# A change to a kernel

A Trainium2 kernel in raw Bass. Each change is traced through the code before it is run; then its result is given, and at the end why.

## The inputs

From the reference program:

~~~python
D_MODEL = 1024
BATCH = 1
SEQ = 256
DEPTH = 2
CHUNK = 64
D_MIX = 1024
RWKV_HEADS = 6
RWKV_HEAD_DIM = 64
RWKV_WIDTH = 384
DECAY_LORA = 64
ICLR_LORA = 64
GATE_LORA = 128
RWKV_IN = 1408
RWKV_GN_EPS = 64e-5
S5_GROUPS = 16
S5_GROUP_CH = 16
S5_WIDTH = 256
S5_STATE = 64
S5_MIN_STEP = 1e-3
S5_MAX_STEP = 1e-1
ATTN_HEADS = 6
ATTN_HEAD_DIM = 64
ATTN_WIDTH = 384
LEFT_CHUNKS = 8
BAND_CHUNKS = 9
BAND = 576
MAX_REL = 128
N_IN = 2816
D_FF = 2816
N_EXPERTS = 8
TOP_K = 2
N_DENSE_LAYERS = (DEPTH + 1) // 2
N_MOE_LAYERS = DEPTH // 2
RMS_EPS = 1e-6
kernel_name = 'hybrid_chunk_streaming_block'
~~~

The reference program's inputs, by name, type and shape:

~~~text
x: float32 [1, 256, 1024]
norm_mix_pre: float32 [2, 1024]
norm_mix_post: float32 [2, 1024]
norm_ffn_pre: float32 [2, 1024]
norm_ffn_post: float32 [2, 1024]
w_in: float32 [2, 1024, 2816]
w_out: float32 [2, 1024, 1024]
rwkv_mu: float32 [2, 1408]
rwkv_w0: float32 [2, 384]
rwkv_w_up: float32 [2, 64, 384]
rwkv_a0: float32 [2, 384]
rwkv_a_up: float32 [2, 64, 384]
rwkv_g_up: float32 [2, 128, 384]
rwkv_k_k: float32 [2, 384]
rwkv_k_a: float32 [2, 384]
rwkv_r_k: float32 [2, 6, 64]
rwkv_ln_w: float32 [2, 384]
rwkv_ln_b: float32 [2, 384]
s5_a_re: float32 [2, 16, 64]
s5_a_im: float32 [2, 16, 64]
s5_log_step: float32 [2, 16]
s5_b_re: float32 [2, 16, 64, 16]
s5_b_im: float32 [2, 16, 64, 16]
s5_c_re: float32 [2, 16, 16, 64]
s5_c_im: float32 [2, 16, 16, 64]
s5_d: float32 [2, 16, 16]
s5_w_glu: float32 [2, 256, 256]
s5_b_glu: float32 [2, 256]
s5_norm: float32 [2, 256]
attn_rel_bias: float32 [2, 6, 257]
attn_norm: float32 [2, 384]
ffn_w_gate: float32 [1, 1024, 2816]
ffn_w_up: float32 [1, 1024, 2816]
ffn_w_down: float32 [1, 2816, 1024]
moe_router: float32 [1, 1024, 8]
moe_w_gate: float32 [1, 8, 1024, 2816]
moe_w_up: float32 [1, 8, 1024, 2816]
moe_w_down: float32 [1, 8, 2816, 1024]
~~~

## The kernel

This version passes the check below. Parts that the changes do not touch are left out, as marked.

~~~python
from contextlib import ExitStack
import numpy as np
import concourse.bass as bass
from concourse import mybir
F32 = mybir.dt.float32
F32R = mybir.dt.float32r
ALU = mybir.AluOpType
ACT = mybir.ActivationFunctionType
AX = mybir.AxisListType
P = 128
D = 1024
S = 256
NT = S // P
KD = D // P
LAYERS = 2
EXPERTS = 8
MORE = 3
COLUMNS = EXPERTS + MORE + 1
F = 2816
FC = 256
CHUNKS = F // FC
WIN = 2816
WT = WIN // P
UNIT = 2048
IN_ORDER = [11, 12, 13, 14, 15, 16, 17, 18, 19, 20, 21, 9, 10, 3, 4, 5, 0, 1, 2, 6, 7, 8]
UNITS = 7
USES = []
# ... lines 28 to 30 left out
NUSES = len(USES)
SPLIT_PLACE = [0, 1, 2, 3] * 3 + [0, 1, 2] * 3 + [0, 1, 2, 3] * 3
AHEAD = 4
assert NUSES == len(SPLIT_PLACE) == 33
EPS = 1e-6
GN_EPS = 64e-5
NEG_HALF_EXP = -0.6065306597126334
TWO_PI = 6.283185307179586
TWO_PI_HI = 6.28125
TWO_PI_LO = TWO_PI - TWO_PI_HI
ROUND = 12582912.0
GELU_C = 0.7978845608028654
COLS = {}
# ... lines 44 to 49 left out
NCOL = _at
LEVELS = 7
CONST = {}
# ... lines 53 to 57 left out
NCONST = _at
def constants():
    i = np.arange(P)
    s, t = i[:, None], i[None, :]
    strict, incl = (s < t), (s <= t)
    level = [((s // (2 * m)) == (t // (2 * m))) & (s % (2 * m) < m) & (t % (2 * m) >= m)
             for m in (1 << np.arange(LEVELS))]
    scan = np.ones((P, S))
    scan[:, ::P] = 0
    parts = [np.eye(P), np.ones((P, P)), (s // 64) == (t // 64), strict, incl, *level, scan,
             np.broadcast_to(i, (P, P))]
    return np.concatenate([np.asarray(a, np.float32) for a in parts], axis=1)
ARENA = {}
def _place(start, items):
    at = start
    for name, n in items:
        ARENA[name] = (at, n)
        at += n
    return at
RING_END = UNITS * UNIT
# ... lines 78 to 81 left out
SCRATCH = _end
# ... lines 83 to 85 left out
MIX_END = SCRATCH + 18432
assert _end <= MIX_END
ARENA_END = _place(MIX_END, [("natural", 2304), ("bonus", 768), ("g", 768)])
# ... lines 89 to 105 left out
SMALL = {}
# ... lines 107 to 115 left out
    def __init__(self):
        self.at = {}
        self.per = {}
        self.final = False
class Engine:
    def __init__(self, name, sems, steps):
        self.name, self.sems, self.steps = name, sems, steps
        self.count, self.part, self.i, self.start = 0, "before", None, 0
    def step(self, name=None):
        self.count += 1
        if name is not None:
            self.steps.at[name] = (self.name, self.count, self.part)
        return self.sems[self.name], 1
    def enter(self, i):
        self.part, self.i, self.start = "loop", i, self.count
    def leave(self, total):
        self.steps.per[self.name] = self.count - self.start
        self.part, self.i, self.count = "after", total, self.start
    def value(self, engine, value, part, back=0):
        if part != "before":
            value = value + self.steps.per.get(engine, 1) * (self.i - back)
        return self.sems[engine], value
    def last(self):
        part = self.part
        if part != "before" and self.count == self.start:
            part = "loop"
        return self.value(self.name, self.count, part)
    def at(self, name, back=0):
        if name not in self.steps.at and self.steps.final:
            raise KeyError(name)
        engine, value, part = self.steps.at.get(name, ("pe", 1 << 12, "before"))
        return self.value(engine, value, part, back)
def build(nc, steps, io):
    ctx = ExitStack()
    with ctx:
        arena = ctx.enter_context(nc.sbuf_tensor("arena", [P, SCRATCH], F32))
        with nc.sbuf_tensor("scratch", [P, ARENA_END - SCRATCH], F32) as scratch:
            pass
        split = ctx.enter_context(nc.sbuf_tensor("split", [P, 4, 2, UNIT], F32R))
        hTr = ctx.enter_context(nc.sbuf_tensor("hTr", [P, 2, KD, S], F32R))
        actTr = ctx.enter_context(nc.sbuf_tensor("actTr", [P, 2, 2, 2, P], F32R))
        ps = ctx.enter_context(nc.psum_tensor("ps", [P, 8, 512], F32))
        sems = {n: ctx.enter_context(nc.semaphore(f"{n}_done")) for n in ("pe", "act", "dve", "pool")}
        unit_filled = [ctx.enter_context(nc.semaphore(f"unit_filled{i}")) for i in range(UNITS)]
        x_loaded = ctx.enter_context(nc.semaphore("x_loaded"))
        const_loaded = ctx.enter_context(nc.semaphore("const_loaded"))
        params_loaded = ctx.enter_context(nc.semaphore("params_loaded"))
        bias_loaded = ctx.enter_context(nc.semaphore("bias_loaded"))
        gain_loaded = ctx.enter_context(nc.semaphore("gain_loaded"))
        router_loaded = ctx.enter_context(nc.semaphore("router_loaded"))
        out_stored = ctx.enter_context(nc.semaphore("out_stored"))
        def V(name, *dims):
            at, n = ARENA[name]
            size = int(np.prod(dims)) if dims else n
            a = arena[:, at:at + size] if at < SCRATCH else scratch[:, at - SCRATCH:at - SCRATCH + size]
            if len(dims) > 1:
                names = "abcd"[:len(dims)]
                a = a.rearrange(f"p ({' '.join(names)}) -> p {' '.join(names)}", **dict(zip(names, dims)))
            return a
        def C(name):
            at, n = CONST[name]
            return V("const")[:, at:at + n]
        def col(name, i=None):
            at, n = COLS[name]
            c = V("cols")
            return c[:, at:at + n] if i is None else c[:, at + i:at + i + 1]
        def sm(name, i=None, n=1):
            at, k = SMALL[name]
            s = V("small")
            return s[:, at:at + k] if i is None else s[:, at + i:at + i + n]
        def unit(i):
            return arena[:, i * UNIT:(i + 1) * UNIT]
        x, hT, hn = V("x", NT, D), V("hT", KD, S), V("hn", NT, D)
        ident, ones, ones_head = C("ident"), C("ones"), C("ones_head")
        E = V("E", 2, 8, S)
        pT, pm = V("pT", 11, 257), V("pm", 11, S)
        AR = V("AR", 3, NT, 2, P)
        kh, bh = V("kh", 3, S), V("bh", 3, S)
        natural = V("natural", 3, NT, 384)
        MAT = V("MAT", 12, 4, P)
# ... lines 196 to 198 left out
        def bc(a, n):
            return a.unsqueeze(2).to_broadcast([P, a.shape[1], n])
# ... lines 201 to 207 left out
        for L in range(LAYERS):
# ... lines 209 to 213 left out
        def place(kind, L, g):
            return number[(kind, L, g)] % UNITS
        def filled(kind, L, g):
            k = number[(kind, L, g)]
            return unit_filled[k % UNITS], 16 * (k // UNITS + 1)
        def filled_of_pass(k, i):
            per_pass = len(range(k % UNITS, NUSES, UNITS))
            return unit_filled[k % UNITS], 16 * (len(statics) // UNITS + k // UNITS + 1) + i * (16 * per_pass)
        def before(k, places):
            same = [q for q in range(NUSES) if places[q] == places[k]]
            earlier = [q for q in same if q < k]
            return (earlier[-1], 0) if earlier else (same[-1], 1)
        turn_before = {USES.index((max(j - 1, 0), 2)) if j else USES.index((2, 0)): j for j in range(CHUNKS)}
        LAST_GATE_UP = USES.index((CHUNKS - 1, 1))
        TURN_GATED, GATHER = 4, 8
        GATED_TURNED = USES.index((TURN_GATED + 1, 0))
# ... lines 230 to 240 left out
            def params(L):
                for k, name in enumerate(["cols", "b_blk", "c_blk", "w_glu", "lora", "g_up"]):
                    sp.dma_start(V(name), io[name][L]).then_inc(params_loaded, 16)
# ... lines 244 to 272 left out
            def rest(expert):
                for k in range(UNITS, NUSES):
                    sp.wait_ge(*en.at(f"moe split {k - UNITS}", back=2 if k - UNITS < AHEAD else 1))
                    sp.dma_start(unit(k % UNITS), io["moe"][expert * NUSES + k]).then_inc(unit_filled[k % UNITS], 16)
# ... lines 277 to 292 left out
        def _(t):
            pe = Engine("pe", sems, steps)
            def mm(out, lhsT, rhs, start=True, stop=True, **kw):
                return nc.tensor.matmul(out, lhsT, rhs, start=start, stop=stop, **kw)
            reader = {}
            def take(banks, by):
                for b in banks:
                    for r in reader.get(b, ()):
                        t.wait_ge(*pe.at(r))
                    reader[b] = (by,) if isinstance(by, str) else tuple(by)
            def hidden(L, which):
                for c in range(KD):
                    take([c], f"{L} {which} hT low {c}" if (L, which) == (0, "ffn") else f"{L} {which} hT {c}")
                    for n in range(NT):
                        t.wait_ge(*pe.at(f"{L} {which} hn {n}"))
                        last = nc.tensor.transpose(ps[:, c, n * P:(n + 1) * P], hn[:, n, c * P:(c + 1) * P], ident)
                    last.then_inc(*pe.step(f"{L} {which} hT psum {c}"))
# ... lines 310 to 312 left out
                def same(p):
                    return (p - 2, 0) if p >= 2 else (parts - 1 - (parts - 1 - p) % 2, 1)
# ... lines 315 to 362 left out
            def gather(tag):
                for b in range(2):
                    for c in range(4 * b, 4 * b + 4):
                        for n in range(NT):
                            last = mm(ps[:, 6 + b, (c % 4) * P:(c % 4 + 1) * P], hn[:, n, c * P:(c + 1) * P],
                                      disp[:, n, :], start=(n == 0), stop=(n == NT - 1))
                    last.then_inc(*pe.step(f"{tag} gathered {b}"))
            def scatter(tag):
                t.wait_ge(*pe.at("moe y taken", back=1))
                t.wait_ge(*pe.at("moe hTe 1", back=1))
                for q in range(4):
                    n, h = q // 2, q % 2
                    mm(ps[:, 4 + q, :], gatedT[:, n, :], y_sb[:, h * 512:(h + 1) * 512]
                       ).then_inc(*pe.step(f"{tag} scattered {q}"))
            def experts():
                t.wait_ge(*pe.at("disp built"))
                gather("first")
                t.wait_ge(*pe.at("first hT low"))
                t.wait_ge(*pe.at(f"first split {AHEAD - 1}"))
                t.wait_ge(*pe.at("no outputs"))
                total = t.value_load(passes[:, 16:17], min_val=EXPERTS, max_val=EXPERTS + MORE)
# ... lines 384 to 386 left out
                    def after(i):
                        if i == 0:
                            scatter("moe")
                        if i == TURN_GATED:
                            t.wait_ge(*pe.at("moe summed 3"))
                            for n in range(NT):
                                last = nc.tensor.transpose(ps[:, 6, n * P:(n + 1) * P], gated[:, n, :], ident)
                            last.then_inc(*pe.step("moe gated turned"))
                        if i == GATHER:
                            t.wait_ge(*pe.at("moe disp built"))
                            t.wait_ge(*pe.at("moe gatedT"))
                            gather("moe")
# ... lines 399 to 401 left out
            def win_tile(L, f):
                k = IN_ORDER.index(f)
                t.wait_ge(*filled("win", L, k // 2))
                return unit(place("win", L, k // 2))[:, (k % 2) * D:(k % 2 + 1) * D].rearrange("p (c m) -> p c m", c=KD)
            def project(L, f, bank):
                if f == 11:
                    for c in range(KD):
                        t.wait_ge(*pe.at(f"{L} mix hT {c}"))
                w = win_tile(L, f)
                take([bank], f"{L} proj {f}")
                for c in range(KD):
                    last = mm(ps[:, bank, 0:S], w[:, c, :], hT[:, c, :], start=(c == 0), stop=(c == KD - 1))
                last.then_inc(*pe.step(f"{L} proj psum {f}"))
                steps.at[f"win {L} {IN_ORDER.index(f) // 2} read"] = ("pe", pe.count, pe.part)
            def scores(L, n):
                keys = (n + 1) * P
                if n == 0:
                    for f in range(13, 19):
                        t.wait_ge(*pe.at(f"{L} proj {f}"))
                take(range(6), f"{L} scores {n} out")
                for h in range(6):
                    r, q = slice(64 * (h // 3), 64 * (h // 3) + 64), h % 3
                    last = mm(ps[:, h, 0:keys], qkT[r, q, n * P:(n + 1) * P], qkT[r, 3 + q, 0:keys])
                last.then_inc(*pe.step(f"{L} scores {n}"))
            def probs_turned(L, n, banks):
                t.wait_ge(*pe.at(f"{L} probs {n}"))
                sprob = V("s", 6, (n + 1) * P)
                for k, m in enumerate(banks):
                    take([m], f"{L} PT {n} {m}")
                    blocks = [(h, jb) for h in range(6) for jb in range(n + 1)][4 * k:4 * k + 4]
                    for i, (h, jb) in enumerate(blocks):
                        last = nc.tensor.transpose(ps[:, m, i * P:(i + 1) * P], sprob[:, h, jb * P:(jb + 1) * P],
                                                   ident)
                    last.then_inc(*pe.step(f"{L} PT psum {n} {m}"))
            def attended(L, n, banks):
                PT = V("PT", 3, 4, P)
                take([1], f"{L} o {n}")
                for n2 in range(n + 1):
                    t.wait_ge(*pe.at(f"{L} vA {n2}"))
                for m in banks:
                    t.wait_ge(*pe.at(f"{L} PT {n} {m}"))
                for h in range(6):
                    head = 2 * (h % 3) + h // 3
                    for jb in range(n + 1):
                        i = h * (n + 1) + jb
                        last = mm(ps[:, 1, head * 64:head * 64 + 64], PT[:, i // 4, i % 4, :],
                                  vA[:, jb, head * 64:head * 64 + 64], start=(jb == 0), stop=(jb == n))
                last.then_inc(*pe.step(f"{L} o psum {n}"))
            def out_turned(L, n, bank):
                t.wait_ge(*pe.at(f"{L} o normed {n}"))
                take([bank], f"{L} oT {n}")
                aO = V("aO", 2, 384)
                for q in range(3):
                    last = nc.tensor.transpose(ps[:, bank, q * P:(q + 1) * P], aO[:, n, q * P:(q + 1) * P], ident)
                last.then_inc(*pe.step(f"{L} oT psum {n}"))
            def s5_in(L, H):
                b_blk = V("b_blk", 2, 2, P)
                t.wait_ge(*pe.at(f"{L} proj {11 + H}"))
                take([4, 5, 6, 7], f"{L} bu {H} read")
                for i in range(4):
                    r = slice(32 * i, 32 * i + 32)
                    for ri in range(2):
                        last = mm(ps[:, 4 + i, ri * S:(ri + 1) * S], b_blk[r, H, ri, :], uT[r, H, :],
                                  start=True, stop=True, tile_position=(32 * i, 0))
                last.then_inc(*pe.step(f"{L} bu {H}"))
            def s5_out(L, H):
                c_blk = V("c_blk", 2, 8, 32)
                t.wait_ge(*pe.at(f"{L} s5 x {H}"))
                t.wait_ge(*pe.at(f"{L} c scaled"))
                take([H], f"{L} y0 {H}")
                for i in range(4):
                    for ri, xx in enumerate((V("z0", 4, S), V("z2", 4, S))):
                        last = mm(ps[32 * i:32 * i + 32, H, 0:S], c_blk[:, ri, 4 * H + i, :], xx[:, i, :],
                                  start=(ri == 0), stop=(ri == 1))
                last.then_inc(*pe.step(f"{L} y psum {H}"))
            t.wait_ge(const_loaded, 16)
            for L in range(LAYERS):
# ... lines 479 to 495 left out
                probs_turned(L, 0, [6, 7])
                scores(L, 1)
                project(L, 3, 6)
                attended(L, 0, [6, 7])
                s5_in(L, 0)
                project(L, 4, 0)
                probs_turned(L, 1, [2, 3, 0])
                project(L, 5, 2)
                attended(L, 1, [2, 3, 0])
                project(L, 0, 3)
                s5_in(L, 1)
                project(L, 1, 3)
                project(L, 2, 2)
                s5_out(L, 0)
                project(L, 6, 3)
                project(L, 7, 2)
                project(L, 8, 3)
                out_turned(L, 0, 3)
                out_turned(L, 1, 2)
                s5_out(L, 1)
                lora, g_up = V("lora"), V("g_up")
                t.wait_ge(*pe.at(f"{L} w_lo tanh"))
                t.wait_ge(*pe.at(f"{L} shifted 9"))
                for q in range(3):
                    take([q], f"{L} decay {q}")
                    mm(ps[:, q, 0:S], lora[0:64, q * P:(q + 1) * P], pm[0:64, 9, :]).then_inc(*pe.step(f"{L} decay psum {q}"))
                for q in range(3):
                    take([3 + q], f"{L} rate {q}")
                    mm(ps[:, 3 + q, 0:S], lora[64:128, q * P:(q + 1) * P], pm[64:128, 9, :]).then_inc(*pe.step(f"{L} rate psum {q}"))
                t.wait_ge(*pe.at(f"{L} g_lo sigmoid"))
                take([6, 7], f"{L} g")
# ... lines 527 to 542 left out
                mm(ps[:, 0, :], ones_head, sq[:, 0:512])
                mm(ps[:, 1, 0:256], ones_head, sq[:, 512:768]).then_inc(*pe.step(f"{L} kk sum"))
                t.wait_ge(*pe.at(f"{L} s5 squared"))
                take([3], f"{L} s5 var")
# ... lines 547 to 553 left out
                mm(ps[:, 2, :], ones_head, sq[:, 0:512])
                mm(ps[:, 3, 0:256], ones_head, sq[:, 512:768]).then_inc(*pe.step(f"{L} rk sum"))
                for k, (src, step) in enumerate([(bh, "bh"), (kh, "kh"), (pm[:, 6:9, :], "shifted 8")]):
                    t.wait_ge(*pe.at(f"{L} {step}"))
# ... lines 558 to 574 left out
                def six(out_bank, lhs, rhs, step):
                    for h in range(6):
                        last = mm(ps[:, out_bank + h // 4, (h % 4) * P:(h % 4 + 1) * P], lhs(h), rhs(h),
                                  start=True, stop=True)
                    last.then_inc(*pe.step(step))
# ... lines 580 to 690 left out
        def _(a):
            act = Engine("act", sems, steps)
            fn = nc.scalar.activation
            def rms(L, which):
                if L == 0 and which == "mix":
                    a.wait_ge(x_loaded, 16)
                for n in range(NT):
                    if not (L == 0 and which == "mix"):
                        a.wait_ge(*act.at(f"{L} x ready {which} {n}"))
                    a.wait_ge(*act.last())
                    fn(V("act")[:, 0:D], x[:, n, :], ACT.Square, accum_out=sm("ss", n)).then_inc(*act.step(f"{L} {which} ss {n}"))
                a.wait_ge(*act.at(f"{L} {which} ss mean"))
                a.wait_ge(*act.last())
                fn(sm("sq"), sm("v"), ACT.Sqrt).then_inc(*act.step(f"{L} {which} root"))
                for c in range(KD):
                    a.wait_ge(*act.at(f"{L} {which} hT psum {c}"))
                    a.wait_ge(*act.last())
                    fn(hTr[:, 0, c, :] if (L, which) == (0, "ffn") else hT[:, c, :], ps[:, c, 0:S], ACT.Copy,
                                scale=col("mix_pre" if which == "mix" else "ffn_pre", c)).then_inc(*act.step(f"{L} {which} hT {c}"))
            def high(tag, name, k, i=None):
                if tag == "moe":
# ... lines 712 to 724 left out
            def ffn(tag, tiles, i=None):
# ... lines 726 to 728 left out
                for k in range(NUSES):
# ... lines 730 to 756 left out
                    for u in splits_after[k]:
                        if u < NUSES:
                            high(tag, tag, u, i)
                        elif loop:
                            high(tag, tag, u - NUSES, i + 1)
            def projected(L, f, bank):
                a.wait_ge(*act.at(f"{L} proj psum {f}"))
                dst = pT[:, f, 1:257] if f < 11 else uT[:, f - 11, :] if f < 13 else qkT[:, f - 13, :]
                fn(dst, ps[:, bank, 0:S], ACT.Copy).then_inc(*act.step(f"{L} proj {f}"))
            def softmax(L, n):
                sprob = V("s", 6, (n + 1) * P)
                a.wait_ge(*act.at(f"{L} max {n}"))
                for h in range(6):
                    fn(sprob[:, h, :], sprob[:, h, :], ACT.Exp, bias=sm("rmax", 6 * n + h),
                       accum_out=sm("rsum", 6 * n + h)).then_inc(*act.step(f"{L} probs {n}" if h == 5 else None))
            def probs_turned(L, n, banks):
                PT = V("PT", 3, 4, P)
                if n:
                    a.wait_ge(*act.at(f"{L} o psum 0"))
                for k, m in enumerate(banks):
                    a.wait_ge(*act.at(f"{L} PT psum {n} {m}"))
                    w = 4 if n or k == 0 else 2
                    fn(PT[:, k, 0:w, :], ps[:, m, 0:w * P].rearrange("p (a b) -> p a b", a=w), ACT.Copy
                       ).then_inc(*act.step(f"{L} PT {n} {m}"))
            def out_root(L, n):
                a.wait_ge(*act.at(f"{L} o {n}"))
                a.wait_ge(*act.last())
                fn(V("act")[:, 0:384], V("aO", 2, 384)[:, n, :], ACT.Square, accum_out=sm("ss", n)).then_inc(*act.step(f"{L} o ss {n}"))
                a.wait_ge(*act.at(f"{L} o ss mean {n}"))
                fn(sm("sq", n), sm("v", n), ACT.Sqrt).then_inc(*act.step(f"{L} o root {n}"))
            def out_turned(L, n, bank):
                a.wait_ge(*act.at(f"{L} oT psum {n}"))
                for q in range(3):
                    fn(hT[:, 5 + q, n * P:(n + 1) * P], ps[:, bank, q * P:(q + 1) * P], ACT.Copy,
                       scale=col("attn_norm", q)).then_inc(*act.step(f"{L} oT {n}" if q == 2 else None))
            for L in range(LAYERS):
                a.wait_ge(params_loaded, 96 * (L + 1))
                rms(L, "mix")
                a.wait_ge(*act.last())
                fn(sm("lr", 0, 8), col("log_step"), ACT.Exp).then_inc(*act.step(f"{L} step"))
                a.wait_ge(*act.at(f"{L} half angle"))
                a.wait_ge(*act.last())
# ... lines 799 to 810 left out
                softmax(L, 0)
                projected(L, 9, 6)
                projected(L, 10, 7)
                probs_turned(L, 0, [6, 7])
                projected(L, 3, 6)
                softmax(L, 1)
                projected(L, 4, 0)
                probs_turned(L, 1, [2, 3, 0])
                projected(L, 5, 2)
                out_root(L, 0)
                projected(L, 0, 3)
                projected(L, 1, 3)
                projected(L, 2, 2)
                projected(L, 6, 3)
                projected(L, 7, 2)
                projected(L, 8, 3)
                out_root(L, 1)
                out_turned(L, 0, 3)
                out_turned(L, 1, 2)
                a.wait_ge(*act.at(f"{L} gelu in"))
                a.wait_ge(*act.last())
                fn(V("z1")[:, 0:512], V("z1")[:, 0:512], ACT.Tanh, scale=GELU_C).then_inc(*act.step(f"{L} gelu tanh"))
                a.wait_ge(*act.at(f"{L} shifted 9"))
                a.wait_ge(*act.last())
                fn(pm[0:64, 9, :], pm[0:64, 9, :], ACT.Tanh).then_inc(*act.step(f"{L} w_lo tanh"))
                a.wait_ge(*act.at(f"{L} shifted 10"))
                a.wait_ge(*act.last())
                fn(pm[:, 10, :], pm[:, 10, :], ACT.Tanh, scale=0.5).then_inc(*act.step(f"{L} g_lo tanh"))
                a.wait_ge(*act.at(f"{L} halved"))
                for q in range(3):
# ... lines 841 to 851 left out
                a.wait_ge(*act.last())
                fn(V("e2"), V("kkn"), ACT.Square).then_inc(*act.step(f"{L} kk squared"))
                a.wait_ge(*act.at(f"{L} glu psum"))
                for m in range(2):
# ... lines 856 to 859 left out
                a.wait_ge(*act.last())
                fn(V("z1")[:, 0:512], V("z0")[:, 0:512], ACT.Square).then_inc(*act.step(f"{L} s5 squared"))
                a.wait_ge(*act.at(f"{L} kk sum out"))
                a.wait_ge(*act.last())
                fn(V("e2"), V("e2"), ACT.Sqrt).then_inc(*act.step(f"{L} kk root"))
                a.wait_ge(*act.at(f"{L} s5 var"))
                a.wait_ge(*act.last())
                fn(V("z1")[:, 512:768], V("z1")[:, 512:768], ACT.Sqrt).then_inc(*act.step(f"{L} s5 root"))
                a.wait_ge(*act.at(f"{L} c centred"))
                a.wait_ge(*act.last())
# ... lines 870 to 905 left out
                a.wait_ge(*act.last())
                fn(V("o2"), V("o1"), ACT.Square).then_inc(*act.step(f"{L} o squared"))
                a.wait_ge(*act.at(f"{L} gn var"))
                a.wait_ge(*act.last())
                fn(V("o2"), V("o2"), ACT.Sqrt).then_inc(*act.step(f"{L} gn root"))
                a.wait_ge(*act.at(f"{L} mixing over"))
                for k in range(AHEAD):
                    high(("ffn", "moe")[L], ("ffn", "first")[L], k)
                for n in range(NT):
                    a.wait_ge(*act.at(f"{L} out psum {n}"))
                    a.wait_ge(*act.last())
                    fn(V("natural")[:, 0:D], ps[:, 2 * n:2 * n + 2, :].rearrange("p a b -> p (a b)"),
                                ACT.Square, accum_out=sm("ss", n)).then_inc(*act.step(f"{L} post square {n}"))
                a.wait_ge(*act.at(f"{L} post ss mean"))
                a.wait_ge(*act.last())
# ... lines 921 to 953 left out
        def _(v):
            dve = Engine("dve", sems, steps)
            ve = nc.vector
            def tt(out, a0, a1, op, step=None):
                v.wait_ge(*dve.last())
                ve.tensor_tensor(out, a0, a1, op).then_inc(*dve.step(step))
            def ts(out, a0, s1, s2, op0, op1=None, step=None):
                v.wait_ge(*dve.last())
                (ve.tensor_scalar(out, a0, s1, s2, op0, op1) if op1 is not None
                         else ve.tensor_scalar(out, a0, s1, None, op0)).then_inc(*dve.step(step))
            def stt(out, a0, s, a1, op0, op1, step=None):
                v.wait_ge(*dve.last())
                ve.scalar_tensor_tensor(out=out, in0=a0, scalar=s, in1=a1, op0=op0, op1=op1).then_inc(*dve.step(step))
            def rstd(L, what, ssname, rootname, width, n=None):
                for s in ssname:
                    v.wait_ge(*dve.at(s))
                s = (lambda k: sm(k)) if n is None else (lambda k: sm(k, n))
                ts(s("v"), s("ss"), 1.0 / width, EPS, ALU.mult, ALU.add, what)
                v.wait_ge(*dve.at(rootname))
                v.wait_ge(*dve.last())
                ve.reciprocal(s("rstd"), s("sq")).then_inc(*dve.step())
            def normed(L, which):
                rstd(L, f"{L} {which} ss mean", [f"{L} {which} ss {n}" for n in range(NT)], f"{L} {which} root", D)
                for n in range(NT):
                    ts(hn[:, n, :], x[:, n, :], sm("rstd", n), None, ALU.mult, None, f"{L} {which} hn {n}")
# ... lines 979 to 1024 left out
            def low(tag, name, k):
                source = unit(place("ffn", 0, k) if tag == "ffn" else k % UNITS)
                v.wait_ge(*dve.at(f"{name} high {k}"))
                tt(split[:, SPLIT_PLACE[k], 1, :], source, split[:, SPLIT_PLACE[k], 0, :], ALU.subtract,
                   f"{name} split {k}")
                steps.at[f"{tag} 0 {k} read"] = ("dve", dve.count, dve.part)
# ... lines 1031 to 1052 left out
            def dispatch(i, name):
                for n in range(NT):
                    at = slot_of[:, n, bass.ds(i, 1)] if dve.part == "loop" else slot_of[:, n, i:i + 1]
                    gate = gate_of[:, n, bass.ds(i, 1)] if dve.part == "loop" else gate_of[:, n, i:i + 1]
                    ts(disp[:, n, :], C("iota"), at, None, ALU.is_equal, None)
                    ts(gated[:, n, :], C("iota"), at, gate, ALU.is_equal, ALU.mult, name)
            def gathered(tag):
                for b in range(2):
                    v.wait_ge(*dve.at(f"{tag} gathered {b}"))
                    tt(hTe[:, 4 * b:4 * b + 4, :], ps[:, 6 + b, :].rearrange("p (c t) -> p c t", c=4),
                       bc(col("ffn_pre")[:, 4 * b:4 * b + 4], P), ALU.mult, f"{tag} hTe {b}")
# ... lines 1064 to 1136 left out
            def hT_low(name):
                v.wait_ge(*dve.at(f"{name} hT high"))
                tt(hTr[:, 1, :, 0:P], hTe, hTr[:, 0, :, 0:P], ALU.subtract, f"{name} hT low")
            def summed(tag, which):
                for q in which:
                    n, h = q // 2, q % 2
                    v.wait_ge(*dve.at(f"{tag} scattered {q}"))
                    part = ffn_sum[:, n, h * 512:(h + 1) * 512]
                    tt(part, part, ps[:, 4 + q, :], ALU.add, f"{tag} summed {q}")
# ... lines 1146 to 1158 left out
                    def at_use(k):
                        if 2 <= k < 6:
                            summed("moe", [k - 2])
                        if k == GATED_TURNED:
                            v.wait_ge(*dve.at("moe gated turned"))
                            dispatch(i + 1, "moe disp built")
                        if USES[k] == (GATHER - 2, 2):
                            gathered("moe")
                        if k == LAST_GATE_UP + 1:
                            hT_low("moe")
# ... lines 1169 to 1171 left out
            def rotated(L, H):
                Er, Ei = E[:, 0, 4 * H:4 * H + 4, :], E[:, 1, 4 * H:4 * H + 4, :]
                z = [V(f"z{i}", 4, S) for i in range(5)]
                v.wait_ge(*dve.at(f"{L} bu {H}"))
                if H:
                    v.wait_ge(*dve.at(f"{L} y psum 0"))
                br, bi = ps[:, 4:8, 0:S], ps[:, 4:8, S:2 * S]
                tt(z[0], br, Er, ALU.mult)
                tt(z[1], bi, Ei, ALU.mult)
                tt(z[2], bi, Er, ALU.mult)
                tt(z[3], br, Ei, ALU.mult, f"{L} bu {H} read")
                tt(z[0], z[0], z[1], ALU.add)
                tt(z[2], z[2], z[3], ALU.subtract)
                for i in range(4):
                    rr = sm("r", 4 * H + i).to_broadcast([P, S])
                    v.wait_ge(*dve.last())
                    ve.tensor_tensor_scan(z[1][:, i, :], rr, z[0][:, i, :], 0.0, ALU.mult, ALU.add).then_inc(*dve.step())
                    v.wait_ge(*dve.last())
                    ve.tensor_tensor_scan(z[3][:, i, :], rr, z[2][:, i, :], 0.0, ALU.mult, ALU.add).then_inc(*dve.step())
                tt(z[0], z[1], Er, ALU.mult)
                tt(z[2], z[3], Ei, ALU.mult)
                tt(z[0], z[0], z[2], ALU.subtract)
                tt(z[2], z[3], Er, ALU.mult)
                tt(z[4], z[1], Ei, ALU.mult)
                tt(z[2], z[2], z[4], ALU.add, f"{L} s5 x {H}")
            def scored(L, n):
                keys, bias = (n + 1) * P, V("bias", 6, 384)
                sprob = V("s", 6, keys)
                v.wait_ge(*dve.at(f"{L} scores {n}"))
                if n:
                    v.wait_ge(*dve.at(f"{L} PT psum 0 7"))
                stt(sprob, ps[:, 0:6, 0:keys], 0.125, bias[:, :, (1 - n) * P:(1 - n) * P + keys],
                    ALU.mult, ALU.add, f"{L} scores {n} out")
                v.wait_ge(*dve.last())
                ve.memset(sprob[0:64, :, keys - 64:keys], -3.0e38).then_inc(*dve.step())
                v.wait_ge(*dve.last())
                ve.tensor_reduce(sm("rmax", 6 * n, 6), sprob, AX.X, ALU.max).then_inc(*dve.step())
                ts(sm("rmax", 6 * n, 6), sm("rmax", 6 * n, 6), -1.0, None, ALU.mult, None, f"{L} max {n}")
            def attended(L, n):
                v.wait_ge(*dve.at(f"{L} probs {n}"))
                v.wait_ge(*dve.last())
                ve.reciprocal(sm("rinv", 6 * n, 6), sm("rsum", 6 * n, 6)).then_inc(*dve.step())
                v.wait_ge(*dve.at(f"{L} o psum {n}"))
                aO = V("aO", 2, 3, 2, 64)
                for par in range(2):
                    tt(aO[:, n, :, par, :], ps[:, 1, 0:384].rearrange("p (a b c) -> p a b c", a=3, b=2)[:, :, par, :],
                       bc(sm("rinv", 6 * n + 3 * par, 3), 64), ALU.mult, f"{L} o {n}")
                rstd(L, f"{L} o ss mean {n}", [f"{L} o ss {n}"], f"{L} o root {n}", 384, n)
                ts(V("aO", 2, 384)[:, n, :], V("aO", 2, 384)[:, n, :], sm("rstd", n), None, ALU.mult, None,
                   f"{L} o normed {n}")
            for L in range(LAYERS):
                normed(L, "mix")
                v.wait_ge(params_loaded, 96 * (L + 1))
                table(L)
                v.wait_ge(*dve.last())
                ve.memset(pT[:, :, 0:1], 0.0).then_inc(*dve.step())
                for f in (12, 14, 16, 18):
                    v.wait_ge(*dve.at(f"{L} proj psum {f}"))
                    dst = uT[:, f - 11, :] if f < 13 else qkT[:, f - 13, :]
                    v.wait_ge(*dve.last())
                    ve.tensor_copy(dst, ps[:, f - 11, 0:S]).then_inc(*dve.step(f"{L} proj {f}"))
                v.wait_ge(*dve.at(f"{L} vA psum 1"))
                v.wait_ge(*dve.last())
                ve.tensor_copy(vA[:, 1, :], ps[:, 4, 0:384]).then_inc(*dve.step(f"{L} vA 1"))
                v.wait_ge(bias_loaded, 16 * (L + 1))
                scored(L, 0)
                scored(L, 1)
                attended(L, 0)
                v.wait_ge(*dve.at(f"{L} E"))
                rotated(L, 0)
                attended(L, 1)
                rotated(L, 1)
                for H in range(2):
                    v.wait_ge(*dve.at(f"{L} y psum {H}"))
                    stt(uT[:, H, :], uT[:, H, :], col("s5_d", H), ps[:, H, 0:S], ALU.mult, ALU.add, f"{L} y0 {H}")
                y, w1, w2 = V("z0")[:, 0:512], V("z1")[:, 0:512], V("z2")[:, 0:512]
                u, var = V("uT"), V("z1")[:, 512:768]
                tt(w1, u, u, ALU.mult)
                ts(w1, w1, 0.044715, 1.0, ALU.mult, ALU.add)
                tt(w1, w1, u, ALU.mult, f"{L} gelu in")
                for f in (9, 10, 3, 4, 5, 0, 1, 2, 6, 7, 8):
                    v.wait_ge(*dve.at(f"{L} proj {f}"))
                    tt(pm[:, f, :], pT[:, f, 0:256], pT[:, f, 1:257], ALU.subtract)
                    stt(pm[:, f, :], pm[:, f, :], col("mu", f), pT[:, f, 1:257], ALU.mult, ALU.add,
                        f"{L} shifted {f}")
                ts(sm("half", 0, 3), col("w0"), 0.5, None, ALU.mult)
                ts(sm("half", 3, 3), col("a0"), 0.5, None, ALU.mult)
                ts(sm("half", 6, 2), col("b_glu"), 0.5, None, ALU.mult, None, f"{L} halved")
                v.wait_ge(*dve.at(f"{L} gelu tanh"))
                stt(y, w1, 1.0, u, ALU.add, ALU.mult)
                ts(y, y, 0.5, None, ALU.mult, None, f"{L} gelu")
                v.wait_ge(*dve.at(f"{L} g_lo tanh"))
                ts(pm[:, 10, :], pm[:, 10, :], 0.5, 0.5, ALU.mult, ALU.add, f"{L} g_lo sigmoid")
                kkn, e1, e2, a_, lw, c = (V(k, 3, S) for k in ("kkn", "e1", "e2", "a", "lw", "c"))
                flat = {k: V(k) for k in ("kkn", "e1", "e2", "a", "lw", "c", "kh", "bh")}
                r_, k_, v_ = pm[:, 0:3, :], pm[:, 3:6, :], pm[:, 6:9, :]
                for q in range(3):
                    ts(kkn[:, q, :], k_[:, q, :], col("k_k", q), None, ALU.mult, None, f"{L} kk")
                v.wait_ge(*dve.at(f"{L} glu"))
                ts(w2, w2, 0.5, 0.5, ALU.mult, ALU.add)
                tt(y, y, w2, ALU.mult, f"{L} s5 y")
                v.wait_ge(*dve.at(f"{L} kk sum"))
                ts(flat["e2"], ps[:, 0:2, :].rearrange("p a b -> p (a b)")[:, 0:768], 1e-24, None, ALU.max, None,
                   f"{L} kk sum out")
                v.wait_ge(*dve.at(f"{L} s5 sum"))
                ts(var, ps[:, 3, 0:S], 1.0 / S, EPS, ALU.mult, ALU.add, f"{L} s5 var")
                v.wait_ge(*dve.at(f"{L} kk root"))
                v.wait_ge(*dve.last())
                ve.reciprocal(flat["e2"], flat["e2"]).then_inc(*dve.step())
                tt(flat["kkn"], flat["kkn"], flat["e2"], ALU.mult)
                v.wait_ge(*dve.at(f"{L} s5 root"))
                v.wait_ge(*dve.last())
                ve.reciprocal(var, var).then_inc(*dve.step())
# ... lines 1285 to 1299 left out
                tt(sm("dec"), c4[:, :, 0, 127], cm[:, :, 0], ALU.subtract)
                tt(sm("dec"), sm("dec"), cm[:, :, 1], ALU.add, f"{L} dec sum")
                tt(V("c", 6, P), V("c", 6, P), bc(sm("cmid"), P), ALU.subtract, f"{L} c centred")
                tt(flat["lw"], flat["c"], flat["lw"], ALU.subtract)
                for q in range(3):
                    ts(bh[:, q, :], a_[:, q, :], 1.0, col("k_a", q), ALU.subtract, ALU.mult)
                stt(k_, bh, 1.0, k_, ALU.add, ALU.mult)
                v.wait_ge(*dve.at(f"{L} grown"))
                for q in range(3):
                    tt(AR[:, q, :, 1, :], r_[:, q, :].rearrange("p (n s) -> p n s", n=NT),
                       e1[:, q, :].rearrange("p (n s) -> p n s", n=NT), ALU.mult, f"{L} r~")
                v.wait_ge(*dve.at(f"{L} grown before"))
                for q in range(3):
                    stt(AR[:, q, :, 0, :], kkn[:, q, :].rearrange("p (n s) -> p n s", n=NT), -1.0,
                        e1[:, q, :].rearrange("p (n s) -> p n s", n=NT), ALU.mult, ALU.mult, f"{L} AR")
                for q in range(3):
                    stt(e1[:, q, :], r_[:, q, :], col("r_k", q), k_[:, q, :], ALU.mult, ALU.mult, f"{L} rk")
                tt(flat["bh"], flat["kkn"], flat["a"], ALU.mult, f"{L} b k")
                v.wait_ge(*dve.at(f"{L} shrunk"))
                tt(flat["bh"], flat["bh"], flat["e2"], ALU.mult, f"{L} bh")
                tt(kh, k_, e2, ALU.mult, f"{L} kh")
                v.wait_ge(*dve.at(f"{L} rk sum"))
                tt(V("bonus"), ps[:, 2:4, :].rearrange("p a b -> p (a b)")[:, 0:768],
                   pm[:, 6:9, :].rearrange("p a b -> p (a b)"), ALU.mult, f"{L} bonus")
                for b in range(3):
                    for n in range(NT):
                        v.wait_ge(*dve.at(f"{L} natural psum {b} {n}"))
                for i in range(12):
                    v.wait_ge(*dve.at(f"{L} mat psum {i}"))
                    tt(MAT[:, i].rearrange("p (a b) c -> p a (b c)", a=2),
                       ps[:, i % 4, :].rearrange("p (a b) -> p a b", a=2),
                       C("masks").unsqueeze(1).to_broadcast([P, 2, 2 * P]), ALU.mult, f"{L} mat {i}")
# ... lines 1332 to 1355 left out
                OT, o1, o2 = V("OT"), V("o1"), V("o2")
                v.wait_ge(*dve.at(f"{L} mean psum"))
                v.wait_ge(*dve.at(f"{L} OT 1"))
                stt(o1, ps[:, 0:2, :].rearrange("p a b -> p (a b)")[:, 0:768], -1.0 / 64, OT, ALU.mult, ALU.add,
                    f"{L} centred")
                v.wait_ge(*dve.at(f"{L} var psum"))
                ts(o2, ps[:, 4:6, :].rearrange("p a b -> p (a b)")[:, 0:768], 1.0 / 64, GN_EPS, ALU.mult, ALU.add,
                   f"{L} gn var")
                v.wait_ge(*dve.at(f"{L} gn root"))
                v.wait_ge(*dve.last())
                ve.reciprocal(o2, o2).then_inc(*dve.step())
# ... lines 1367 to 1412 left out
        def _(g):
            pool = Engine("pool", sems, steps)
            def tt(out, a0, a1, op, step=None):
                g.wait_ge(*pool.last())
                nc.gpsimd.tensor_tensor(out, a0, a1, op).then_inc(*pool.step(step))
            for L in range(LAYERS):
                g.wait_ge(*pool.at(f"{L} c scaled"))
                g.wait_ge(*pool.last())
                nc.gpsimd.memset(E[:, 0, :, 0:1], 1.0).then_inc(*pool.step())
                g.wait_ge(*pool.last())
                nc.gpsimd.memset(E[:, 1, :, 0:1], 0.0).then_inc(*pool.step())
                g.wait_ge(*pool.last())
                nc.gpsimd.tensor_copy(E[:, 0, :, 1], sm("cs", 0, 8)).then_inc(*pool.step())
                g.wait_ge(*pool.last())
                nc.gpsimd.tensor_copy(E[:, 1, :, 1], sm("sn", 0, 8)).then_inc(*pool.step(f"{L} E"))
                m = 2
                w0, w1 = V("natural")[:, 0:1016].rearrange("p (a b) -> p a b", a=8), \
# ... lines 1430 to 1436 left out
                        ar, ai = E[:, 0, :, a0], E[:, 1, :, a0]
                        o0, o1 = w0[:, :, 0:n], w1[:, :, 0:n]
                        tt(o0, ar, br, ALU.mult)
                        tt(o1, ai, bi, ALU.mult)
                        tt(E[:, 0, :, out], o0, o1, ALU.subtract)
                        tt(o0, ar, bi, ALU.mult)
                        tt(o1, ai, br, ALU.mult)
                        tt(E[:, 1, :, out], o0, o1, ALU.add, f"{L} E")
                    m *= 2
                for lv in range(1, LEVELS):
                    for n in range(NT):
                        g.wait_ge(*pool.at(f"{L} Pm psum {lv - 1} {n}"))
                        if lv == 1:
                            g.wait_ge(*pool.at(f"{L} T 0 {n}"))
                        level = C("level")[:, lv * P:(lv + 1) * P].unsqueeze(1).to_broadcast([P, 6, P])
                        tt(Am[:, n], MAT[:, n * 6:n * 6 + 6, 0, :], level, ALU.mult, f"{L} Am {lv} {n}")
def kernel(**inputs):
    import concourse.bacc as _bacc
    from concourse.bass_utils import run_bass_kernel_spmd as _run
    L = LAYERS
    i = {k: np.asarray(v) for k, v in inputs.items()}
    def tiles(a, n):
        return a.reshape(L, n, P).transpose(0, 2, 1)
    def groups(a):
        return a.reshape(L, 8, P).transpose(0, 2, 1)
# ... lines 1462 to 1479 left out
    def ffn(gate, up, down):
        n = gate.shape[0]
        gu = np.stack([gate.reshape(n, KD, P, CHUNKS, FC), up.reshape(n, KD, P, CHUNKS, FC)], axis=4)
        gu = gu.transpose(0, 3, 2, 1, 4, 5).reshape(n, CHUNKS, P, KD * 512)
        dn = down.reshape(n, CHUNKS, 2, P, D).transpose(0, 1, 3, 2, 4).reshape(n, CHUNKS, P, 2 * D)
        chunks = np.concatenate([gu, dn], axis=3).reshape(n, CHUNKS, P, 3, UNIT).transpose(0, 1, 3, 2, 4)
        chunks = chunks.reshape(n, NUSES, P, UNIT)[:, [3 * c + third for c, third in USES]]
        return chunks.reshape(n * NUSES, P, UNIT)
# ... lines 1488 to 1508 left out
    for _ in range(2):
        nc = _bacc.Bacc("TRN2", target_bir_lowering=False, num_devices=1)
        io = {k: nc.dram_tensor(f"in_{k}", a.shape, mybir.dt.from_np(a.dtype), kind="ExternalInput").ap()
              for k, a in arrays.items()}
        io["out"] = nc.dram_tensor("out_0", (S, D), F32, kind="ExternalOutput").ap()
# ... lines 1514 to 1518 left out
~~~

## The check

Each version is built for the chip and then run in the instruction-level simulator with its race detector on. The run must end, and the outputs must be finite and agree with the reference within bounds. A version can fail by a data race, a semaphore race, a deadlock, NaN or inf, wrong values, a read of memory that it has not written, or a refusal by the build. The simulator fills memory that was never written with NaN and refuses most reads of bytes that still belong to an earlier tile.

## Change 1, to the kernel above

~~~diff
--- before.py
+++ after.py
@@ -435,7 +435,8 @@
                     last.then_inc(*pe.step(f"{L} PT psum {n} {m}"))
             def attended(L, n, banks):
                 PT = V("PT", 3, 4, P)
-                take([1], f"{L} o {n}")
+                bank = (1, 3)[n]
+                take([bank], f"{L} o {n}")
                 for n2 in range(n + 1):
                     t.wait_ge(*pe.at(f"{L} vA {n2}"))
                 for m in banks:
@@ -444,7 +445,7 @@
                     head = 2 * (h % 3) + h // 3
                     for jb in range(n + 1):
                         i = h * (n + 1) + jb
-                        last = mm(ps[:, 1, head * 64:head * 64 + 64], PT[:, i // 4, i % 4, :],
+                        last = mm(ps[:, bank, head * 64:head * 64 + 64], PT[:, i // 4, i % 4, :],
                                   vA[:, jb, head * 64:head * 64 + 64], start=(jb == 0), stop=(jb == n))
                 last.then_inc(*pe.step(f"{L} o psum {n}"))
             def out_turned(L, n, bank):
@@ -502,15 +503,15 @@
                 probs_turned(L, 1, [2, 3, 0])
                 project(L, 5, 2)
                 attended(L, 1, [2, 3, 0])
-                project(L, 0, 3)
+                project(L, 0, 0)
                 s5_in(L, 1)
-                project(L, 1, 3)
-                project(L, 2, 2)
+                project(L, 1, 2)
+                project(L, 2, 0)
                 s5_out(L, 0)
-                project(L, 6, 3)
-                project(L, 7, 2)
-                project(L, 8, 3)
-                out_turned(L, 0, 3)
+                project(L, 6, 2)
+                project(L, 7, 4)
+                project(L, 8, 5)
+                out_turned(L, 0, 6)
                 out_turned(L, 1, 2)
                 s5_out(L, 1)
                 lora, g_up = V("lora"), V("g_up")
@@ -778,12 +779,6 @@
                     w = 4 if n or k == 0 else 2
                     fn(PT[:, k, 0:w, :], ps[:, m, 0:w * P].rearrange("p (a b) -> p a b", a=w), ACT.Copy
                        ).then_inc(*act.step(f"{L} PT {n} {m}"))
-            def out_root(L, n):
-                a.wait_ge(*act.at(f"{L} o {n}"))
-                a.wait_ge(*act.last())
-                fn(V("act")[:, 0:384], V("aO", 2, 384)[:, n, :], ACT.Square, accum_out=sm("ss", n)).then_inc(*act.step(f"{L} o ss {n}"))
-                a.wait_ge(*act.at(f"{L} o ss mean {n}"))
-                fn(sm("sq", n), sm("v", n), ACT.Sqrt).then_inc(*act.step(f"{L} o root {n}"))
             def out_turned(L, n, bank):
                 a.wait_ge(*act.at(f"{L} oT psum {n}"))
                 for q in range(3):
@@ -817,15 +812,21 @@
                 projected(L, 4, 0)
                 probs_turned(L, 1, [2, 3, 0])
                 projected(L, 5, 2)
-                out_root(L, 0)
-                projected(L, 0, 3)
-                projected(L, 1, 3)
-                projected(L, 2, 2)
-                projected(L, 6, 3)
-                projected(L, 7, 2)
-                projected(L, 8, 3)
-                out_root(L, 1)
-                out_turned(L, 0, 3)
+                projected(L, 0, 0)
+                projected(L, 1, 2)
+                projected(L, 2, 0)
+                projected(L, 6, 2)
+                projected(L, 7, 4)
+                projected(L, 8, 5)
+                for n in range(NT):
+                    a.wait_ge(*act.at(f"{L} o {n}"))
+                    a.wait_ge(*act.last())
+                    fn(V("act")[:, 0:384], V("aO", 2, 384)[:, n, :], ACT.Square, accum_out=sm("ss", n)
+                       ).then_inc(*act.step(f"{L} o ss {n}"))
+                a.wait_ge(*act.at(f"{L} o ss mean"))
+                a.wait_ge(*act.last())
+                fn(sm("sq"), sm("v"), ACT.Sqrt).then_inc(*act.step(f"{L} o root"))
+                out_turned(L, 0, 6)
                 out_turned(L, 1, 2)
                 a.wait_ge(*act.at(f"{L} gelu in"))
                 a.wait_ge(*act.last())
@@ -1214,11 +1215,8 @@
                 v.wait_ge(*dve.at(f"{L} o psum {n}"))
                 aO = V("aO", 2, 3, 2, 64)
                 for par in range(2):
-                    tt(aO[:, n, :, par, :], ps[:, 1, 0:384].rearrange("p (a b c) -> p a b c", a=3, b=2)[:, :, par, :],
+                    tt(aO[:, n, :, par, :], ps[:, (1, 3)[n], 0:384].rearrange("p (a b c) -> p a b c", a=3, b=2)[:, :, par, :],
                        bc(sm("rinv", 6 * n + 3 * par, 3), 64), ALU.mult, f"{L} o {n}")
-                rstd(L, f"{L} o ss mean {n}", [f"{L} o ss {n}"], f"{L} o root {n}", 384, n)
-                ts(V("aO", 2, 384)[:, n, :], V("aO", 2, 384)[:, n, :], sm("rstd", n), None, ALU.mult, None,
-                   f"{L} o normed {n}")
             for L in range(LAYERS):
                 normed(L, "mix")
                 v.wait_ge(params_loaded, 96 * (L + 1))
@@ -1236,11 +1234,15 @@
                 v.wait_ge(bias_loaded, 16 * (L + 1))
                 scored(L, 0)
                 scored(L, 1)
-                attended(L, 0)
                 v.wait_ge(*dve.at(f"{L} E"))
                 rotated(L, 0)
+                attended(L, 0)
                 attended(L, 1)
                 rotated(L, 1)
+                rstd(L, f"{L} o ss mean", [f"{L} o ss {n}" for n in range(NT)], f"{L} o root", 384)
+                for n in range(NT):
+                    ts(V("aO", 2, 384)[:, n, :], V("aO", 2, 384)[:, n, :], sm("rstd", n), None, ALU.mult, None,
+                       f"{L} o normed {n}")
                 for H in range(2):
                     v.wait_ge(*dve.at(f"{L} y psum {H}"))
                     stt(uT[:, H, :], uT[:, H, :], col("s5_d", H), ps[:, H, 0:S], ALU.mult, ALU.add, f"{L} y0 {H}")
@@ -1249,7 +1251,7 @@
                 tt(w1, u, u, ALU.mult)
                 ts(w1, w1, 0.044715, 1.0, ALU.mult, ALU.add)
                 tt(w1, w1, u, ALU.mult, f"{L} gelu in")
-                for f in (9, 10, 3, 4, 5, 0, 1, 2, 6, 7, 8):
+                for f in (9, 10, 3, 4, 5):
                     v.wait_ge(*dve.at(f"{L} proj {f}"))
                     tt(pm[:, f, :], pT[:, f, 0:256], pT[:, f, 1:257], ALU.subtract)
                     stt(pm[:, f, :], pm[:, f, :], col("mu", f), pT[:, f, 1:257], ALU.mult, ALU.add,
@@ -1264,7 +1266,8 @@
                 ts(pm[:, 10, :], pm[:, 10, :], 0.5, 0.5, ALU.mult, ALU.add, f"{L} g_lo sigmoid")
                 kkn, e1, e2, a_, lw, c = (V(k, 3, S) for k in ("kkn", "e1", "e2", "a", "lw", "c"))
                 flat = {k: V(k) for k in ("kkn", "e1", "e2", "a", "lw", "c", "kh", "bh")}
-                r_, k_, v_ = pm[:, 0:3, :], pm[:, 3:6, :], pm[:, 6:9, :]
+                r_, k_ = pm[:, 0:3, :], pm[:, 3:6, :]
+                v.wait_ge(*dve.at(f"{L} shifted 8"))
                 for q in range(3):
                     ts(kkn[:, q, :], k_[:, q, :], col("k_k", q), None, ALU.mult, None, f"{L} kk")
                 v.wait_ge(*dve.at(f"{L} glu"))
@@ -1306,6 +1309,7 @@
                 stt(k_, bh, 1.0, k_, ALU.add, ALU.mult)
                 v.wait_ge(*dve.at(f"{L} grown"))
                 for q in range(3):
+                    v.wait_ge(*dve.at(f"{L} shifted 2"))
                     tt(AR[:, q, :, 1, :], r_[:, q, :].rearrange("p (n s) -> p n s", n=NT),
                        e1[:, q, :].rearrange("p (n s) -> p n s", n=NT), ALU.mult, f"{L} r~")
                 v.wait_ge(*dve.at(f"{L} grown before"))
@@ -1319,6 +1323,7 @@
                 tt(flat["bh"], flat["bh"], flat["e2"], ALU.mult, f"{L} bh")
                 tt(kh, k_, e2, ALU.mult, f"{L} kh")
                 v.wait_ge(*dve.at(f"{L} rk sum"))
+                v.wait_ge(*dve.at(f"{L} shifted 8"))
                 tt(V("bonus"), ps[:, 2:4, :].rearrange("p a b -> p (a b)")[:, 0:768],
                    pm[:, 6:9, :].rearrange("p a b -> p (a b)"), ALU.mult, f"{L} bonus")
                 for b in range(3):
@@ -1443,6 +1448,15 @@
                         tt(o1, ai, br, ALU.mult)
                         tt(E[:, 1, :, out], o0, o1, ALU.add, f"{L} E")
                     m *= 2
+                for first in (0, 6):
+                    for f in range(first, first + 3):
+                        g.wait_ge(*pool.at(f"{L} proj {f}"))
+                    three = slice(first, first + 3)
+                    now, was, out = pT[:, three, 1:257], pT[:, three, 0:256], pm[:, three, :]
+                    mu = bc(col("mu")[:, three], S)
+                    tt(out, was, now, ALU.subtract)
+                    tt(out, out, mu, ALU.mult)
+                    tt(out, out, now, ALU.add, f"{L} shifted {first + 2}")
                 for lv in range(1, LEVELS):
                     for n in range(NT):
                         g.wait_ge(*pool.at(f"{L} Pm psum {lv - 1} {n}"))
~~~

### Trace

1. Hunks in order.
- PE `attended`: output bank becomes `(1, 3)[n]`.
- PE order list: projections 0,1,2,6,7,8 move to banks 0,2,0,2,4,5, and `out_turned(L, 0, ...)` to bank 6.
- ACT: `out_root` is removed. One block squares both `o {n}`, waits for `o ss mean`, and takes one Sqrt of `sm("v")`.
- DVE `attended`: reads bank `(1, 3)[n]` and loses its rstd. `rotated(L, 0)` now precedes `attended(L, 0)`. One rstd over both rows follows `rotated(L, 1)`.
- DVE shift loop keeps 9,10,3,4,5. `v_` goes. Waits on `shifted 8`, `shifted 2` and `shifted 8` are added.
- Pool: after E, it waits for six projections and writes `pm[:, 0:3]` and `pm[:, 6:9]` with three `tt` each.

2. PE banks, run through `take`. `scores(L, 1)` registers `scores 1 out` on banks 0..5. `project 3` takes bank 6. `attended 0` takes bank 1 after `scores 1 out`. `s5_in 0` takes 4..7 after `scores 1 out`, `proj 3` and the earlier bank 7 reader. `project 4` uses bank 0. `probs_turned 1` takes 2, 3, 0, and bank 0 waits for `proj 4`. `project 5` takes bank 2 after `PT 1 2`. `attended 1` takes bank 3 after `PT 1 3`, and also waits for that copy as an operand.

3. Next, `project 0` takes bank 0 after `PT 1 0`. `s5_in 1` waits for `bu 0 read`. `project 1` takes bank 2 after `proj 5`, and `project 2` takes bank 0 after `proj 0`. `s5_out 0` takes bank 0 after `proj 2`. `project 6` takes bank 2 after `proj 1`. `project 7` and `project 8` take 4 and 5 after `bu 1 read`. `out_turned 0` takes 6 after `bu 1 read`, and `out_turned 1` takes 2 after `proj 6`. `s5_out 1` takes bank 1 after `o 0`. Later `rate 0` on bank 3 waits for `o 1`, and `g` on bank 6 waits for `oT 0`. ACT's `projected` calls name the same banks in the same order. Every reuse is ordered against its reader, by bank, as the Trainium skill (PSUM) asks.

4. Does the new order deadlock? DVE `rotated 0` needs `bu 0`, E and nothing from `attended 0`. `bu 0` needs ACT `proj 3`, which follows `softmax 0` and the PT copies; DVE's `scored` calls already ran. `attended 1` needs `o psum 1`, whose chain is PT 1 copies, `project 5` and bank 3. `attended 1`, now on bank 3, no longer needs `o 0`, so moving DVE `attended 0` later blocks nothing there.

5. `project 7` waits for `bu 1 read`. `rotated 1` waits for `bu 1` and `y psum 0`, both issued by PE before `project 7`. `s5_out 0` needs `s5 x 0`, finished before DVE `attended 0`. ACT reaches the squares after `proj 8`. DVE, after `rotated 1`, waits for `o ss 0` and `o ss 1`; ACT then waits for `o ss mean`, DVE for `o root`, PE for `o normed 0`. `y psum 1` comes after both `out_turned`, and DVE waits for it only after writing `o normed 1`. No cycle appears.

6. Statistics. `rstd(..., 384)` with `n=None` uses the whole `sm("v")`, `sm("ss")`, `sm("sq")`, as `normed` does for two rows. ACT wrote columns 0 and 1 of `ss` and DVE waits for both. The width is 384, so the value is unchanged. `o {n}` names the second parity's step, so ACT sees a complete row.

7. Pool shift. Are the inputs written? `pT[:, f, 1:257]` comes from ACT `proj f`, which Pool awaits. Column 0 comes from DVE's memset. That precedes DVE's `proj 14`, which PE awaits in `scores(L, 0)` before the psum steps of projections 0..8, so the chain reaches Pool. `mu` is loaded before the `c scaled` chain that starts Pool. The arithmetic `(was - now) * mu + now` matches the removed DVE form. All operands are SBUF, legal for GpSimd, and `bc` gives [P, 3, 256]. Each `tt` waits for its predecessor, covering the warning about Q7 cores.

8. Consumers of pm. `k_` is rows 3..5, still DVE's. `r_` is read under `shifted 2`. `bonus` waits for `shifted 8`, and PE's printed transpose list also awaits it. Pool waits only for ACT projections at this point, and DVE's wait before `kkn` comes after `rotated 1` and `y psum 1`, so there is no cycle. Whether the omitted DVE lines use `v_` cannot be told.

9. Does removing `out_root` drop a guard on memory? Formerly `rotated 0` followed `o root 0`, which ACT issued after the PT 1 copies. Now z0..z4 may be written while softmax 1 and the PE turns still read `s`. `qkT` and `bias` are dead by then, since `scored 1` has run. PT and vA were possibly live before too. So only overlap of z with `s` matters, and the arena lines that place them are left out.

10. Pool now writes pm before DVE's S5 work ends. `proj 2` completes after PE's in-order `attended 1`, so `s`, PT, `qkT` and vA are dead. E, z3, z4 and aO may be live; their placement is left out too. z0..z2 and pT were already live beside pm in the old code.

11. Does Pool's later read of pT meet an overwrite? `kkn` sits behind `wait_ge(shifted 8)`, so it and everything after `kk`, including ACT's `e2` square, is closed. ACT's decay and rate outputs are released by `halved`, which no longer follows all shifts. Their destinations are in omitted lines, so an overlap with pT stays unknown.

12. Forecast: banks, values and semaphore chains close in the printed lines. The riskiest new access is Pool's read of pT and write of pm, closed by the `proj f` waits and by the `shifted 8` wait before `kkn`. What remains is a data race through an unseen overlap. A pass is the likelier outcome.

Verdict before the run: it passes the check (chance of passing: 69 in 100).

### Result

The version passed the check.

## Why change 1 passed

A near version failed with a data race:

~~~text
RaceCondition: Single-core race (core 0)
WRITE(scratch) without proper synchronization with prior op READ(scratch) which is Pool instruction #94, but this WRITE is only synchronized with Pool instructions through #93.
Prior Instruction I-8346 :  PL TensorTensor wait:S[pool_done]>=88 out=[dt.float32@scratch_set+4364:[[22272, 128], [1, 768]]] in=[dt.float32@scratch_set+1536:[[22272, 128], [257, 3], [1, 256]], dt.float32@scratch_set+1537:[[22272, 128], [257, 3], [1, 256]]] op=AluOpType.subtract  update:S[pool_done]++1
[cut]
~~~

From that version to this one:

~~~diff
--- before.py
+++ after.py
@@ -1268,4 +1268,5 @@
                 flat = {k: V(k) for k in ("kkn", "e1", "e2", "a", "lw", "c", "kh", "bh")}
                 r_, k_ = pm[:, 0:3, :], pm[:, 3:6, :]
+                v.wait_ge(*dve.at(f"{L} shifted 8"))
                 for q in range(3):
                     ts(kkn[:, q, :], k_[:, q, :], col("k_k", q), None, ALU.mult, None, f"{L} kk")
~~~

The new risk is the shift moved to Pool. Pool reads `pT` late, while DVE goes on to reuse scratch. The message's prior op is a Pool subtract with inputs at scratch offsets 1536 and 1537, stride 257, three rows of 256. That is `tt(out, was, now, ALU.subtract)` in its first pass, rows 0 to 2, writing `pm` at 4364. The unordered write knew Pool only through #93, one instruction short of this read, #94.

The single added line is `v.wait_ge(*dve.at(f"{L} shifted 8"))` before the `kkn` loop. The message is cut before the writer, so the writer is likely the `kkn` write or one released by it. The lines that would show whether `kkn` lies over `pT` are not printed.

`shifted 8` is the last of Pool's six shift instructions, and each waits for its predecessor, so the wait covers all of Pool's reads of `pT`. In the kernel before the change DVE did all the shifts itself before `kkn`, and its own in-order waits protected them. The rule, from the message and the code: a write over bytes that another engine reads must wait for that read, even when the writer does not use its result.

On a chip. No chip run of this version is shown, and a pass in the simulator leaves that open.

The trace in hindsight. The forecast was right. Step 11 decided it: it closed the read of `pT` with the wait before `kkn`, the very line the near version lacks. One loose detail: step 8 says "Pool waits only for ACT projections at this point", which holds for waits on other engines; each Pool `tt` also waits on `pool.last()`, as step 7 says. The absence of a cycle is unaffected. Steps 8, 9, 10 and 11 left doubts on unprinted lines: use of `v_`, placement of z beside `s`, of E, z3, z4 and aO beside `pm`, and the decay and rate outputs beside `pT`. The pass settles these for the simulator. Step 7's claim on `mu` also rests on the left-out `c scaled` lines.

To carry over. When work that reads a buffer moves to another engine, find the first later write over those bytes on the old engine and check that it waits for the last moved read, even if it consumes none of the moved results.
